# A change to a kernel

A Trainium2 kernel in raw Bass. Each change is traced through the code before it is run; then its result is given, and at the end why.

## The inputs

From the reference program:

~~~python
D_MODEL = 1024
BATCH = 1
SEQ = 1024
DEPTH = 2
DEC_BATCH = 1
DEC_SEQ = 64
PAST_LEN = 128
CHUNK = 64
PLE_DIM = 256
ALPHA = (2 * DEPTH) ** 0.25
BETA = (8 * DEPTH) ** -0.25
NORM_EPS = 1e-5
A_WIDTH = D_MODEL // 2
A_BLOCKS = 8
A_BLOCK_DIM = A_WIDTH // A_BLOCKS
A_CONV = 4
A_C = 8.0
B_HEADS = 4
B_HEAD_DIM = 128
B_WIDTH = B_HEADS * B_HEAD_DIM
B_CONV = 4
C_HEAD_DIM = 64
C_WIDTH = D_MODEL // 2
C_HEADS = C_WIDTH // C_HEAD_DIM
C_DECAY_LORA = 64
C_AAA_LORA = 64
C_GATE_LORA = 128
C_LNX_EPS = 64e-5
C_PROJ = 3 * C_WIDTH + C_DECAY_LORA + C_AAA_LORA + C_GATE_LORA
D_HEADS = 4
D_Q_LORA = 384
D_KV_LORA = 256
D_NOPE = 128
D_ROPE = 64
D_V = 128
D_WIDTH = D_HEADS * D_V
D_PROJ = D_Q_LORA + D_KV_LORA + D_ROPE
MLA_SCALE = (D_NOPE + D_ROPE) ** -0.5
ROPE_THETA = 10000.0
Q_BLOCK = 128
D_FF = 2816
FFN_CONV = 3
IN0 = 2 * A_WIDTH + 4 * B_WIDTH + 2 * B_HEADS
IN1 = C_PROJ + D_PROJ
kernel_name = 'hybrid_streaming_encoder_step'
~~~

The reference program's inputs, by name, type and shape:

~~~text
x_prompt: float32 [1, 1024, 1024]
x_sample: float32 [1, 64, 1024]
state_a_conv: float32 [1, 3, 512]
state_a_h: float32 [1, 512]
state_b_conv: float32 [1, 3, 1536]
state_b_s: float32 [1, 4, 128, 128]
state_c_shift: float32 [1, 1, 1792]
state_c_s: float32 [1, 8, 64, 64]
cache_d_ckv: float32 [1, 128, 256]
cache_d_krope: float32 [1, 128, 64]
state_ffn_conv: float32 [2, 1, 2, 5632]
p_prompt: float32 [2, 1, 1024, 256]
p_sample: float32 [2, 1, 64, 256]
w_in0: float32 [1024, 3080]
a_conv_w: float32 [4, 512]
a_conv_b: float32 [512]
a_w_r: float32 [8, 64, 64]
a_b_r: float32 [512]
a_w_i: float32 [8, 64, 64]
a_b_i: float32 [512]
a_lambda: float32 [512]
b_conv_w: float32 [4, 1536]
b_a_log: float32 [4]
b_dt_bias: float32 [4]
b_norm_g: float32 [128]
w_out0: float32 [1024, 1024]
w_in1: float32 [1024, 2496]
c_mu: float32 [1792]
c_w0: float32 [512]
c_w2: float32 [64, 512]
c_a0: float32 [512]
c_a2: float32 [64, 512]
c_g2: float32 [128, 512]
c_k_k: float32 [512]
c_k_a: float32 [512]
c_r_k: float32 [8, 64]
c_lnx_g: float32 [512]
c_lnx_b: float32 [512]
d_qa_g: float32 [384]
d_w_qb: float32 [384, 768]
d_kva_g: float32 [256]
d_w_kvb: float32 [256, 1024]
w_out1: float32 [1024, 1024]
ln_mix_g: float32 [2, 1024]
ln_mix_b: float32 [2, 1024]
ffn_w_up: float32 [2, 1024, 5632]
ffn_conv_w: float32 [2, 3, 5632]
ffn_conv_b: float32 [2, 5632]
ffn_w_down: float32 [2, 2816, 1024]
ln_ffn_g: float32 [2, 1024]
ln_ffn_b: float32 [2, 1024]
ple_w_gate: float32 [2, 1024, 1024]
ple_b_gate: float32 [2, 1024]
ple_w_proj: float32 [2, 256, 1024]
~~~

## The kernel

This version passes the check below. Parts that the changes do not touch are left out, as marked.

~~~python
def _np():
    import numpy as np
    return np
def column_plan():
    names = [("a_conv_w0", 4), ("a_conv_w1", 4), ("a_conv_w2", 4), ("a_conv_w3", 4)]
    plan, at = {}, 0
    for name, n in [("conv0_w0", 16), ("conv0_w1", 16), ("conv0_w2", 16), ("conv0_w3", 16), ("conv0_b", 16),
                    ("a_b_r", 4), ("a_b_i", 4), ("a_lambda", 4), ("b_norm_g", 1), ("c_mu", 14), ("c_w0", 4), ("c_a0", 4),
                    ("c_k_k", 4), ("c_k_a", 4), ("c_r_k", 4), ("c_lnx_g", 4), ("c_lnx_b", 4), ("d_qa_g", 3), ("d_kva_g", 2)]:
        plan[name] = at
        at += n
    for layer in range(2):
# ... lines 13 to 18 left out
    plan, at = {}, 0
# ... lines 20 to 27 left out
    plan, at = {}, 0
# ... lines 29 to 33 left out
def lay_out(inp):
# ... lines 35 to 37 left out
    def tokens(sample, prompt):
        n = sample.shape[1]
        t = np.zeros((n, NT), f32)
# ... lines 41 to 43 left out
    def unit(w):
        k, m = w.shape
        u = w.reshape(k // 128, 128, m // 128, 128).transpose(1, 2, 0, 3).reshape(128, -1)
        out = np.zeros((128, 1024), f32)
# ... lines 48 to 74 left out
    w1 = a["w_in1"]
    full(w1[:, :1792])
    full(w1[:, 1792:2432])
    full(np.concatenate([w1[:, 2432:2496], w1[:, 2432:2496]], 1))
# ... lines 79 to 94 left out
    columns = np.zeros((128, ncol), f32)
# ... lines 96 to 114 left out
    small = np.zeros((128, nsmall), f32)
# ... lines 116 to 126 left out
    swap = np.zeros((128, 128), f32)
# ... lines 128 to 133 left out
    w_gates = np.zeros((128, 2, 4, 128), f32)
# ... lines 135 to 146 left out
    pos = np.zeros(NT, f32)
# ... lines 148 to 178 left out
    for at in (3, 0):
        out.append(rows(conv[:, 0:4], at, 3))
    for at in (1, 0):
        out.append(rows(h, at, 1)[0])
    for at in (3, 0):
# ... lines 184 to 186 left out
    for at in (1, 0):
# ... lines 188 to 193 left out
    for at in (2, 0):
        out.append(np.stack([rows(f[:, i * 44:(i + 1) * 44], at, 2) for i in range(2)]))
    return tuple(out)
def build(nc, io, NU):
# ... lines 198 to 212 left out
    with ctx:
# ... lines 214 to 232 left out
        def at(name, shape, offset, dt=F32):
            assert offset % 32 == 0
            n = 4
            for x in shape[1:]:
                n *= x
            assert offset + n <= SLAB, (name, offset + n, SLAB)
            return nc.alloc_sbuf_tensor_at(name, shape, dt, offset=base + offset)
# ... lines 240 to 265 left out
        PH, PL = at("PH", [128, 2, NT], AR + 18 * TILE, F32R), at("PL", [128, 2, NT], AR + 20 * TILE, F32R)
# ... lines 267 to 311 left out
        CIN = both("CIN", 24, 64)
        A_B, B_B, K_B, V_B, LM_B, W_B, TA_B, AK_B, BT_B, KT_B, VT_B = [both(x, 4, 128) for x in (
            "A_B", "B_B", "K_B", "V_B", "LM_B", "W_B", "TA_B", "AK_B", "BT_B", "KT_B", "VT_B")]
# ... lines 315 to 318 left out
        TT_B, U_B, X_S, U_S = V_B, K_B, W_S, B_S
        ZEROED = [x[p] for x in (A_B, B_B, K_B, V_B, LM_B, W_B, AK_B, BT_B, KT_B, VT_B) for p in range(2)] + [MB]
# ... lines 321 to 390 left out
        c_in, c_pe, c_act, c_dve, c_pool = [[sem("%s%d" % (x, p)) for p in range(2)] for x in (
            "c_in", "c_pe", "c_act", "c_dve", "c_pool")]
        x_hi, x_lo, x_out, y_out = sem("x_hi"), sem("x_lo"), sem("x_out"), sem("y_out")
        OUT_UNIT, OUT_PART = (24, 108 + 26), (0, 72 + 5)
        def up_unit(l, g):
            return OUT_UNIT[l] + 8 + 6 * g - 2
        def down_unit(l, g):
            return OUT_UNIT[l] + 8 + 6 * g + 8
        class Stages:
            def __init__(self, *names):
                self.index = {n: k + 1 for k, n in enumerate(names)}
                self.count = len(names)
            def at(self, i, name):
                return i * self.count + self.index[name] + 1
            def before(self, i):
                return i * self.count + 1
        LEVELS = 7
        G_PE = Stages("rows", "gram", "qk", "k_turned", "v_turned", "m_turned",
                      *[x + str(l) for l in range(1, 7) for x in ("w", "tt", "ta")][:-1], "ks", "v_new", "o", "s")
        G_DVE = Stages("decayed", "diff", "lower", "qk", "q_in", "m0", "t0", "m1",
                       *[x for l in range(1, 6) for x in ("tt%d" % l, "ta%d" % l, "m%d" % (l + 1))], "tt6", "r", "s")
        def level_mask(l):
            return small("level", 128, 128 * l)
        G_ACT = Stages("staged", "exps", "ko", "vb", *["w%d" % l for l in range(1, 7)], "v_new", "out")
        def heads_of(x):
            if x.shape[1] == 4:
                return x.unsqueeze(2).to_broadcast([128, 4, 128])
            return x.unsqueeze(1).to_broadcast([128, 4, 128])
        def per_head(bank):
            return PS[:, bank, :].rearrange("p (h n) -> p h n", h=4)
        class Steps:
            def __init__(self, eng, s):
                self.eng, self.sem, self.n, self.i, self.per = eng, s, 0, None, 0
            def value(self):
                return self.n if self.i is None else self.i * self.per + self.n
            def __call__(self, instruction):
                instruction.then_inc(self.sem, 1)
                self.n += 1
                self.eng.wait_ge(self.sem, self.value())
            def enter(self, i, per):
                self.i, self.per, self.start = i, per, self.n
            def leave(self, count):
                assert self.n - self.start == self.per, (self.n - self.start, self.per)
                self.n, self.i = self.start + self.per * count, None
        def banks(slot, width=BW):
            return PS[:, 4 * slot:4 * slot + 4, 0:width]
# ... lines 437 to 444 stand in the diff
                self.count = len(names)
            def at(self, j, name):
                return j[0] * self.count + (self.index[name] + self.count * j[1])
        C_PE = ChunkStages("l", "kg", "bg", "mt", "vt",
                           *[x + str(l) for l in C_LEVELS for x in (("lw", "ta", "tt") if l < 5 else ("lw", "tt"))],
                           "x", "u", "m", "o")
        C_ACT = ChunkStages("px", "pi", "bt", "kt", "vs", "vt",
                            *[x + str(l) for l in C_LEVELS for x in ("ws", "wb")[:2 - (l == 5)]], "x", "u", "o", "mb")
        C_DVE = ChunkStages("scan", "as", "bs", "kb", "rs", "lm0", "ta0", "rb", "ak", "rk", "tt0", "lm1",
                            *[x for l in C_LEVELS for x in ["tt%d" % l] + (["ta%d" % l, "lm%d" % (l + 1)] if l < 5 else [])],
                            "u", "m0", "m")
        E_PE = Stages("w", "a", "g", "norm", "bonus")
        E_ACT = Stages("w", "a", "g", "square", "ln", "inv")
# ... lines 458 to 464 stand in the diff
        def starts_set(j):
            return isinstance(j[0], int) and j == (0, 0)
        def is_first(j, p):
            return isinstance(j[0], int) and j == (0, 0) and p == 0
        def other(j, p):
            return (j[0], j[1] - 1) if p == 0 else j
        def chunk_columns(j, p):
            if is_sample(j):
                return slice(S0, S0 + 64)
            first = P0 + 64 * p + 128 * j[1]
            return slice(first, first + 64) if isinstance(j[0], int) else ds(128 * j[0] + first, 64)
        def run_chunks(eng, do):
            def together(first, j0, p0, second, j1, p1):
                for n in range(max(len(first), len(second))):
                    if n < len(second):
                        do(second[n], j1, p1)
                    if n < len(first):
                        do(first[n], j0, p0)
            for x in FIRST:
                do(x, (0, 0), 0)
            together(FIRST, (0, 0), 1, SECOND, (0, 0), 0)
            with eng.Fori(1, 8) as i:
                together(FIRST, (i, 0), 0, SECOND, (i, -1), 1)
                together(FIRST, (i, 0), 1, SECOND, (i, 0), 0)
            together(FIRST, C_SAMPLE, 0, SECOND, (0, 7), 1)
            for x in SECOND:
                do(x, C_SAMPLE, 0)
        DECAY = 0.6065306597126334
        def stacked(p, n, half):
            return PS[:, 4 * p + n, 256 * half:256 * half + 256].rearrange("p (m n) -> p m n", m=4)
        def pairs_of(x, n=64):
            return x.unsqueeze(1).to_broadcast([x.shape[0], 4, n])
        def half(h):
            return slice(64 * h, 64 * h + 64)
        PAIR_ID, PAIR_ONES = small("pair_identity", 64), small("pair_ones", 128)
        def flat(x):
            return x[:, :, :].rearrange("p m n -> p (m n)")
        def k_group(p):
            return PS[:, 4 * p + 1:4 * p + 3, 0:384]
        IN1 = 108
        D_SCALE = 192.0 ** -0.5
        STEPS = 9
        def queries(n):
            return (P0 + 128 * n if n < 8 else S0), 128
# ... lines 509 to 528 left out
        def _(sp):
# ... lines 530 to 557 left out
            for p in range(2):
                sp.wait_ge(e_out[p], 64)
            def load_tokens(p, columns):
                for first, rows_of in ((0, CROW[0:4]), (4, CROW[8:12]), (8, PROW)):
                    n = rows_of.shape[0]
                    sp.dma_start(CIN[p][:, first:first + n, :], rows_of[:, :, columns].rearrange("a p n -> p a n"))\
                      .then_inc(c_in[p], 16)
            sp.dma_start(MS[1][:, :, :], io["s_c"]).then_inc(c_state_in, 16)
            for p in range(2):
                load_tokens(p, chunk_columns((0, 0), p))
            with sp.Fori(0, 7) as i:
                for p in range(2):
                    sp.wait_ge(c_pool[p], C_POOL.at((i, 0), "v"))
                    sp.wait_ge(c_dve[p], C_DVE.at((i, 0), "rs"))
                    load_tokens(p, chunk_columns((i, 1), p))
            sp.wait_ge(c_pool[0], C_POOL.at((0, 7), "v"))
            sp.wait_ge(c_dve[0], C_DVE.at((0, 7), "rs"))
            load_tokens(0, chunk_columns(C_SAMPLE, 0))
            sp.wait_ge(c_act[0], C_ACT.at(C_SAMPLE, "mb"))
            for m in range(4):
                if m >= 2:
                    sp.wait_ge(f_dve, F_DVE.at(m - 2, "gated") - 1)
                sp.dma_start(BGL[m % 2][:, :, :], BROW.rearrange("(k m) p n -> m p k n", m=4)[m]).then_inc(f_in[m % 2], 16)
            load_units(OUT_UNIT[1] // 2 + 2, NU // 2)
            sp.wait_ge(kept_ready, 1)
            sp.dma_start(io["kept"], KEPT[:, :]).then_inc(outs_done, 16)
            sp.wait_ge(outs_done, 16)
        @block.gpsimd
        def _(pool):
            ZERO = EPS[:, 3:4]
            def zeros(h):
                return EPS[half(h), 3:4].unsqueeze(2).to_broadcast([64, 4, 64])
            pool.wait_ge(eps_set, 4)
            def split_units(first, last):
                with pool.Fori(first, last) as i:
                    for s in range(2):
                        pool.wait_ge(raw_in[s], 16 * i + 16)
                        pool.wait_ge(unit_done, 2 * i + s + 1)
                        nc.gpsimd.tensor_tensor(WHI[:, s, :], RAW[:, s, :], ZERO.to_broadcast([128, 1024]), ALU.add)\
                            .then_inc(hi_split, 1)
                        pool.wait_ge(hi_split, 2 * i + s + 1)
                        nc.gpsimd.tensor_tensor(WLO[:, s, :], RAW[:, s, :], WHI[:, s, :], ALU.subtract)\
                          .then_inc(unit_split, 1)
            split_units(0, OUT_UNIT[1] // 2 + 1)
# ... lines 602 to 611 stand in the diff
                last.then_inc(c_pool[p], 1)
# ... lines 613 to 618 stand in the diff
            split_units(OUT_UNIT[1] // 2 + 1, NU // 2)
        @block.tensor
        def _(pe):
            pe.sem_inc(unit_done, 2)
            pe.wait_ge(xl_ready, 8)
            with pe.Fori(0, 12) as i:
                for s in range(2):
                    pe.wait_ge(unit_split, 2 * i + s + 1)
                    pe.wait_ge(slot_act, 2 * i + s + 1)
                    matmul_unit(s, s, 0, 8, XH, XL).then_inc(unit_done, 1)
            pe.wait_ge(slot_act, 26)
            pe.wait_ge(ba_split, 1)
            for c in range(9):
                t0 = P0 + 128 * c if c < 8 else S0
                n = 0
                for k in range(8):
                    for x, w in ((XH, WBAH), (XL, WBAH), (XH, WBAL)):
                        last = nc.tensor.matmul(PS[:, 7, 8 * c:8 * c + 8], x[:, k, t0:t0 + 128],
                                                w[:, 8 * k:8 * k + 8], start=n == 0, stop=n == 23)
                        n += 1
            last.then_inc(ba_done, 1)
            pe.wait_ge(g_ready, 1)
            nc.tensor.matmul(PS[:, 7, 128:164], UPPER, GB[:, :], start=True, stop=True).then_inc(ba_done, 1)
            pe.wait_ge(gates_in, 16)
            for m in range(4):
                if m:
                    pe.wait_ge(rg_read, 2 * m)
                for g in range(2):
                    if g:
                        pe.wait_ge(ba_copied, 2)
                    for b in range(NB):
                        last = nc.tensor.matmul(PS[:, 4 * g + b, 0:BW], RGW[:, g, m, :],
                                                XCQ[:, m, b * BW:(b + 1) * BW], start=True, stop=True)
                    last.then_inc(rg_done, 1)
            for j in range(8):
                pe.wait_ge(sq_ready, j + 1)
                if j >= 2:
                    pe.wait_ge(norm_root, j - 1)
                for b in range(NB):
                    last = nc.tensor.matmul(PS[:, 4 * (j % 2) + b, 0:BW], ONES, RN[j % 2][:, b * BW:(b + 1) * BW],
                                            start=True, stop=True)
                last.then_inc(norm_sum, 1)
            pe.wait_ge(norm_root, 8)
            for p in range(2):
# ... lines 663 to 881 left out
                last.then_inc(a_out, 1)
            def back(i, hh, n):
                t0, nq = queries(n)
                s, g = 18 * i + 9 * hh + n, (9 * hh + n) % 2
                pe.wait_ge(a_scaled, s + 2)
                pe.wait_ge(a_hi, 2 * s + 1)
                nc.tensor.transpose(PS[:, 7, 0:nq], OB[0:nq, g, :], IDENT[0:nq, 0:nq]).then_inc(a_back, 1)
            pe.wait_ge(v_read, 10)
            order = [(hh, n) for hh in range(2) for n in range(STEPS)]
            pe.sem_inc(a_scores, 1)
            pe.sem_inc(a_turned, 1)
            pe.sem_inc(a_out, 1)
            with pe.Fori(0, 2) as i:
                scores(i, 0, 0)
                for x, (hh, n) in enumerate(order):
                    if x + 1 < len(order):
                        scores(i, *order[x + 1])
                    weigh(i, hh, n)
                    back(i, hh, n)
            def c_blocks(out, lhs, rhs, more=()):
                terms = [(lhs, rhs)] + list(more)
                for m in range(4):
                    for n, (l, r) in enumerate(terms):
                        last = nc.tensor.matmul(out[:, m, :], l[:, m, :], r if len(r.shape) == 2 else r[:, m, :],
                                                start=n == 0, stop=n == len(terms) - 1)
                return last
            def c_step(name, j, p):
                b, s = 4 * p, c_pe[p]
                level = int(name[1:]) if name[0] in "wt" else 0
                if name == "prep2":
                    pe.wait_ge(c_pool[p], C_POOL.at(j, "a"))
                    pe.wait_ge(c_dve[p], C_DVE.at(j, "bs"))
                    c_blocks(stacked(p, 0, 0), A_B[p], B_S[p]).then_inc(s, 1)
                    pe.wait_ge(c_dve[p], C_DVE.at(j, "rs"))
                    for m in range(4):
                        last = nc.tensor.matmul(k_group(p)[:, m // 2, 192 * (m % 2):192 * (m % 2) + 192], K_B[p][:, m, :],
                                                ARI[p][:, m, :], start=True, stop=True)
                    last.then_inc(s, 1)
                    pe.wait_ge(c_pool[p], C_POOL.at(j, "b"))
                    for m in range(4):
                        last = nc.tensor.matmul(per_head(b + 3)[:, m, :], B_B[p][:, m, :], ARI[p][:, m, 64:192],
                                                start=True, stop=True)
                    last.then_inc(s, 1)
                elif name == "prep3":
# ... lines 926 to 931 stand in the diff
                    c_blocks(stacked(p, 1, 0), LM_B[p], TT_S[p]).then_inc(s, 1)
                elif name[0] == "t":
                    if level < 5:
                        pe.wait_ge(c_act[p], C_ACT.at(j, "wb%d" % level))
                        by_head(b + 3, W_B[p], TA_B[p]).then_inc(s, 1)
                    else:
                        pe.wait_ge(c_act[p], C_ACT.at(j, "ws5"))
                    c_blocks(stacked(p, 2, 0), TA_B[p], W_S[p]).then_inc(s, 1)
                elif name == "carry1":
                    state = MS[is_sample(j)]
                    if is_sample(j):
                        pe.wait_ge(c_state_in, 16)
                    elif not is_first(j, p):
                        pe.wait_ge(c_dve[1 - p], C_DVE.at(other(j, p), "m"))
                    pe.wait_ge(c_act[p], C_ACT.at(j, "vt"))
                    c_blocks(stacked(p, 1, 0), A_B[p], state, [(AK_B[p], V_S[p])]).then_inc(s, 1)
                elif name == "carry2":
                    pe.wait_ge(c_act[p], C_ACT.at(j, "x"))
                    pe.wait_ge(c_dve[p], C_DVE.at(j, "tt5"))
                    c_blocks(stacked(p, 2, 0), TT_B[p], X_S[p]).then_inc(s, 1)
                elif name == "carry3":
                    pe.wait_ge(c_act[p], C_ACT.at(j, "u"))
                    c_blocks(stacked(p, 3, 0), BT_B[p], U_S[p], [(KT_B[p], V_S[p])]).then_inc(s, 1)
                    if is_sample(j):
                        pe.wait_ge(c_state_set, 1)
                    elif not is_first(j, p):
                        pe.wait_ge(c_act[1 - p], C_ACT.at(other(j, p), "mb"))
                    pe.wait_ge(c_dve[p], C_DVE.at(j, "u"))
                    c_blocks(stacked(p, 1, 0), MB, ARI[p][:, :, 64:128], [(U_B[p], RB_S[p]), (VT_B[p], RK_S[p])])\
                        .then_inc(s, 1)
            def e_product(m, use, lhs, rhs, partitions):
                for n in range(NB):
                    last = nc.tensor.matmul(PS[:, 4 * ((5 * m + use) % 2) + n, 0:BW], lhs, rhs[partitions, n * BW:(n + 1) * BW],
                                            start=True, stop=True)
                return last
            whole = slice(0, 128)
            pe.wait_ge(a_hi, 73)
            pe.wait_ge(lora_in, 16)
            pe.wait_ge(wg_ready, 2)
            for m in range(4):
                if m:
                    pe.wait_ge(e_act, E_ACT.at(m - 1, "ln") - 1)
                e_product(m, 0, LORA[0:64, 0, 128 * m:128 * m + 128], WG[:, 0, :], half(0)).then_inc(e_pe, 1)
                if m:
                    pe.wait_ge(e_dve, E_DVE.at(m - 1, "bonus") - 1)
                e_product(m, 1, LORA[64:128, 0, 128 * m:128 * m + 128], WG[:, 0, :], half(1)).then_inc(e_pe, 1)
# ... lines 978 to 985 left out
            pe.wait_ge(c_act[0], C_ACT.at(C_SAMPLE, "mb"))
# ... lines 987 to 1003 left out
        def _(act):
# ... lines 1005 to 1295 left out
            for j in range(10):
                if j < 9:
                    act.wait_ge(v_done, j + 1)
                else:
                    act.wait_ge(unit_done, IN1 + 26 + 2)
                nc.scalar.activation(VTOK[:, j, :], PS[:, j % 8, :], ACT.Copy).then_inc(v_read, 1)
            def probs(i, hh, n):
                t0, nq = queries(n)
                s, g = 18 * i + 9 * hh + n, (9 * hh + n) % 2
                nk = 256 if n == 8 else 128 * (n + 1)
                act.wait_ge(a_max, s + 1)
                act.wait_ge(a_turned, s)
                nc.scalar.activation(PB[0:nq, g, 0:nk], PS[0:nq, 2 * g:2 * g + 2, :].rearrange("p b n -> p (b n)")[:, 0:nk],
                                     ACT.Exp, scale=D_SCALE, bias=AST[g][0:nq, 0:1], accum_out=AST[g][0:nq, 1:2])\
                  .then_inc(a_probs, 1)
            def keys(i, hh, n):
                s = 18 * i + 9 * hh + n
                act.wait_ge(a_turned, s + 2)
                act.wait_ge(a_out, s + 1)
                nk = 256 if n == 8 else 128 * min(4, n + 1)
                nc.scalar.activation(PTB[:, 0:nk], PS[:, 4, 0:nk], ACT.Copy).then_inc(a_keys, 1)
            def scaled(i, hh, n):
                t0, nq = queries(n)
                s, g = 18 * i + 9 * hh + n, (9 * hh + n) % 2
                act.wait_ge(a_out, s + 2)
                act.wait_ge(a_inv, s + 1)
                own = 64 if n == 8 else 128
                nc.scalar.activation(OB[0:nq, g, :], PS[0:nq, 6, 0:128], ACT.Copy, scale=AST[g][0:nq, 2:3]).then_inc(a_scaled, 1)
                act.wait_ge(a_back, s + 1)
                nc.scalar.activation(XH[:, ds(2 * i + hh + 4, 1), t0:t0 + own].rearrange("p a n -> p (a n)"), PS[:, 7, 0:own],
                                     ACT.Copy).then_inc(a_hi, 1)
            order = [(hh, n) for hh in range(2) for n in range(STEPS)]
            with act.Fori(0, 2) as i:
                act.wait_ge(a_scores, 18 * i + 1)
                nc.scalar.activation(QRS[:, :], QR[:, ds(i, 1), :].rearrange("p a n -> p (a n)"), ACT.Copy)
                for hh in range(2):
                    nc.scalar.activation(QS[:, hh, :], QN[:, ds(2 * i + hh, 1), :].rearrange("p a n -> p (a n)"), ACT.Copy)\
                      .then_inc(q_staged, 1)
                probs(i, 0, 0)
                for x, (hh, n) in enumerate(order):
                    if x + 1 < len(order):
                        probs(i, *order[x + 1])
                    keys(i, hh, n)
                    scaled(i, hh, n)
# ... lines 1340 to 1346 stand in the diff
                elif name == "prep2":
                    act.wait_ge(c_pe[p], C_PE.at(j, "bg"))
                    act.wait_ge(c_dve[p], C_DVE.at(j, "rb"))
                    for h in range(2):
                        last = nc.scalar.activation(BT_B[p][half(h), :, half(h)], per_head(4 * p + 3)[half(h), :, 64:128],
                                                    ACT.Copy, scale=-1.0)
                    last.then_inc(s, 1)
                    act.wait_ge(c_dve[p], C_DVE.at(j, "rk"))
                    for h in range(2):
                        last = nc.scalar.activation(
                            KT_B[p][half(h), :, half(h)].rearrange("p (b m) n -> p b m n", b=2),
                            k_group(p)[half(h), :, :].rearrange("p b (m n) -> p b m n", m=2)[:, :, :, 128:192], ACT.Copy)
                    last.then_inc(s, 1)
                elif name == "prep3":
                    act.wait_ge(c_pe[p], C_PE.at(j, "vt"))
                    nc.scalar.activation(V_S[p][:, :, :], stacked(p, 2, 0), ACT.Copy).then_inc(s, 1)
                    for h in range(2):
                        last = nc.scalar.activation(VT_B[p][half(h), :, half(h)], stacked(p, 2, 0)[half(h), :, :], ACT.Copy)
                    last.then_inc(s, 1)
                elif name[0] == "w":
                    act.wait_ge(c_pe[p], C_PE.at(j, "lw%d" % level))
                    nc.scalar.activation(W_S[p][:, :, :], stacked(p, 1, 0), ACT.Copy).then_inc(s, 1)
                    if level < 5:
                        for h in range(2):
                            last = nc.scalar.activation(W_B[p][half(h), :, half(h)], stacked(p, 1, 0)[half(h), :, :], ACT.Copy)
                        last.then_inc(s, 1)
                elif name == "carry1":
                    act.wait_ge(c_pe[p], C_PE.at(j, "x"))
                    nc.scalar.activation(X_S[p][:, :, :], stacked(p, 1, 0), ACT.Copy).then_inc(s, 1)
                elif name == "carry2":
                    act.wait_ge(c_pe[p], C_PE.at(j, "u"))
                    nc.scalar.activation(U_S[p][:, :, :], stacked(p, 2, 0), ACT.Copy).then_inc(s, 1)
                elif name == "carry3":
                    if is_sample(j):
                        act.wait_ge(c_state_in, 16)
                        act.wait_ge(c_pe[1], C_PE.at((0, 7), "o"))
                        for h in range(2):
                            last = nc.scalar.activation(MB[half(h), :, half(h)], MS[1][half(h), :, :], ACT.Copy)
# ... lines 1385 to 1390 stand in the diff
                    last.then_inc(s, 1)
            act.wait_ge(a_hi, 73)
            act.wait_ge(e_wg, 16)
            nc.scalar.activation(WG[0:64, 0, :], WG[0:64, 0, :], ACT.Tanh).then_inc(wg_ready, 1)
            nc.scalar.activation(WG[:, 1, :], WG[:, 1, :], ACT.Sigmoid).then_inc(wg_ready, 1)
            for m in range(4):
                p = m % 2
                if m >= 2:
                    act.wait_ge(e_out[p], 32)
                act.wait_ge(e_pe, E_PE.at(m, "w") - 1)
                nc.scalar.activation(rows(PREP[p][:, SIGR, :]), banks((5 * m) % 2), ACT.Sigmoid, bias=col("c_w0", m))\
                  .then_inc(e_act, 1)
                act.wait_ge(e_pe, E_PE.at(m, "a") - 1)
                nc.scalar.activation(rows(PREP[p][:, KKAR, :]), banks((5 * m + 1) % 2), ACT.Sigmoid, bias=col("c_a0", m))\
                  .then_inc(e_act, 1)
                act.wait_ge(e_pe, E_PE.at(m, "g") - 1)
                nc.scalar.activation(rows(BG[p][:, GR, :]), banks((5 * m + 2) % 2), ACT.Copy).then_inc(e_act, 1)
                act.wait_ge(e_dve, E_DVE.at(m, "kk0") - 1)
                nc.scalar.activation(NORM[p][:, :], PREP[p][:, KKR, :], ACT.Square).then_inc(e_act, 1)
                act.wait_ge(e_pe, E_PE.at(m, "norm") - 1)
                nc.scalar.activation(rows(NORM[p][:, :]), banks((5 * m + 3) % 2), ACT.Ln, bias=EPS[:, 1:2]).then_inc(e_act, 1)
                act.wait_ge(e_act, E_ACT.at(m, "ln") - 1)
                nc.scalar.activation(NORM[p][:, :], NORM[p][:, :], ACT.Exp, scale=-0.5).then_inc(e_act, 1)
            act.wait_ge(c_ready, 1)
            run_chunks(act, c_step)
            def f_ln(m):
                act.wait_ge(f_var, m + 1)
                nc.scalar.activation(rows(INC[m % 2][:, :]), banks(1), ACT.Ln, bias=EPS[:, 2:3], scale=1 / 64).then_inc(f_act, 1)
                act.wait_ge(f_act, F_ACT.at(m, "ln") - 1)
                nc.scalar.activation(INC[m % 2][:, :], INC[m % 2][:, :], ACT.Exp, scale=-0.5).then_inc(f_act, 1)
                act.wait_ge(f_dve, F_DVE.at(m, "scaled") - 1)
                nc.scalar.activation(CO[:, m, :], CO[:, m, :], ACT.Identity, scale=col("c_lnx_g", m),
                                     bias=col("c_lnx_b", m)).then_inc(f_act, 1)
                act.wait_ge(f_dve, F_DVE.at(m, "gated") - 1)
                nc.scalar.activation(XH[:, m, :], CO[:, m, :], ACT.Copy).then_inc(f_act, 1)
            for m in range(4):
                act.wait_ge(f_dve, F_DVE.at(m, "centred") - 1)
                nc.scalar.activation(SQC[m % 2][:, :], CO[:, m, :], ACT.Square).then_inc(f_act, 1)
                f_ln(m)
            for n, (out, p, j) in enumerate((("s_c_p", 1, (0, 7)), ("s_c_s", 0, C_SAMPLE))):
                act.wait_ge(c_dve[p], C_DVE.at(j, "m"))
                act.dma_start(io[out], MS[n][:, :, :]).then_inc(c_state_out, 16)
            act.wait_ge(c_state_out, 32)
            act.wait_ge(f_dve, F_DVE.at(3, "lo") - 1)
# ... lines 1435 to 1441 left out
        def _(dve):
# ... lines 1443 to 1452 left out
            with dve.Fori(0, 8) as i:
                step.enter(i, 10)
                for s in range(2):
# ... lines 1456 to 1462 left out
                    for j in (1, 2):
                        step(nc.vector.scalar_tensor_tensor(y, U0[:, s, 4 - j:NT - j], col_at("conv0_w%d" % (3 - j), 2 * i + s),
                                                            y, ALU.mult, ALU.add))
                    nc.vector.scalar_tensor_tensor(y, U0[:, s, 1:NT - 3], col_at("conv0_w0", 2 * i + s), y,
                                                   ALU.mult, ALU.add).then_inc(conv_done, 1)
# ... lines 1468 to 1470 left out
            step(nc.vector.tensor_tensor(GTMP[:, 0, :].rearrange("p (c h) -> p c h", h=4), PSBA[:, :, 4:8],
                                         small("dt_bias", 36).rearrange("p (c h) -> p c h", h=4), ALU.add))
            nc.vector.scalar_tensor_tensor(GTMP[:, 1, :], GTMP[:, 0, :], -1.0, GTMP[:, 0, :], ALU.mult, ALU.max).then_inc(ba_vec, 1)
            dve.wait_ge(ba_act, 4)
            step(nc.vector.scalar_tensor_tensor(GTMP[:, 0, :], GTMP[:, 0, :], 0.0, GTMP[:, 1, :], ALU.max, ALU.add))
# ... lines 1476 to 1483 left out
            step(nc.vector.tensor_tensor(LAM[:, 0:4], LAM[:, 0:4], LAM[:, 4:8], ALU.add))
            step(nc.vector.tensor_scalar(LAM[:, 12:16], LAM[:, 0:4], 8.0, None, ALU.mult))
            nc.vector.tensor_scalar(LAM[:, 8:12], LAM[:, 0:4], -8.0, None, ALU.mult).then_inc(lam_vec, 1)
            for m in range(4):
# ... lines 1488 to 1490 left out
                step(nc.vector.tensor_scalar(MIX[0][:, :], MIX[3][:, :], 1.0, None, ALU.add))
# ... lines 1492 to 1497 left out
                step(nc.vector.tensor_tensor_scan(MIX[0][:, S0:S0 + 64], MIX[2][:, S0:S0 + 64], MIX[1][:, S0:S0 + 64],
                                                  small("h0", 1, m), ALU.mult, ALU.add))
                step(nc.vector.tensor_tensor_scan(MIX[0][:, P0:NT], MIX[2][:, P0:NT], MIX[1][:, P0:NT], 0.0,
                                                  ALU.mult, ALU.add))
# ... lines 1502 to 1552 left out
            def carry(i, p, state):
# ... lines 1554 to 1558 left out
                nc.vector.tensor_tensor(RR[p][:, :, :], RR[p][:, :, :], VB[p][:, :, :], ALU.add).then_inc(s, 1)
# ... lines 1560 to 1563 left out
                nc.vector.tensor_tensor(state[:, :, :], state[:, :, :], per_head(b + 3), ALU.add).then_inc(s, 1)
# ... lines 1565 to 1600 left out
            def norm(n):
                dve.wait_ge(ln_mean, 1 + n)
                for k in range(8):
                    nc.vector.scalar_tensor_tensor(rows(Y[:, k, :]), banks(0), -1 / 1024, rows(Y[:, k, :]),
                                                   ALU.mult, ALU.add).then_inc(ln_sub, 1)
# ... lines 1606 to 1628 left out
            def convolve(l, g, t):
# ... lines 1630 to 1636 left out
                step(nc.vector.scalar_tensor_tensor(y, u[:, 3:NT - 1], col_at("ffn_w1%d" % l, f), y, ALU.mult, ALU.add))
                nc.vector.scalar_tensor_tensor(y, u[:, 2:NT - 2], col_at("ffn_w0%d" % l, f), y, ALU.mult, ALU.add)\
# ... lines 1639 to 1649 left out
            def add_down(l, g, unit):
                for m in range(8):
# ... lines 1652 to 1655 left out
                    nc.vector.tensor_tensor(rows(Y[:, m, :]), rows(Y[:, m, :]), banks(m % 2), ALU.add)\
                      .then_inc(down_read, 1)
            def layer_end(l):
# ... lines 1659 to 1665 left out
                with dve.Fori(0, 4) as i:
                    for s in range(2):
                        dve.wait_ge(unit_done, 2 * i + s + first + 3)
                        nc.vector.scalar_tensor_tensor(
                            rows(Y[:, ds(2 * i + s, 1), :].rearrange("p a n -> p (a n)")),
                            rows(XR[:, ds(2 * i + s, 1), :].rearrange("p a n -> p (a n)")), ALPHA, banks(s),
                            ALU.mult, ALU.add).then_inc(out_read, 1)
# ... lines 1673 to 1694 left out
                with dve.Fori(0, 4) as i:
                    step.enter(i, 2)
                    for s in range(2):
# ... lines 1698 to 1703 left out
                        nc.vector.tensor_tensor(y, y, SG[s][:, :], ALU.add).then_inc(gate_added, 1)
# ... lines 1705 to 1711 left out
            with dve.Fori(0, 7) as i:
                step.enter(i, 10)
                for s in range(2):
# ... lines 1715 to 1721 left out
                    nc.vector.scalar_tensor_tensor(DX[:, s, 4:NT], DX[:, s, 4:NT], col_at("c_mu", 2 * i + s), U1[:, s, 4:NT],
                                                   ALU.mult, ALU.add).then_inc(shifted, 1)
# ... lines 1724 to 1738 left out
            def rotate(out, x, slot, tmp, done):
                step(nc.vector.tensor_tensor(rows(tmp), banks(slot), rows(ROPE[:, 1, :]), ALU.mult))
                step(nc.vector.tensor_tensor(out, x, ROPE[:, 0, :], ALU.mult))
                nc.vector.tensor_tensor(out, out, tmp, ALU.add).then_inc(done, 1)
# ... lines 1743 to 1752 left out
                s, g = 18 * i + 9 * hh + n, (9 * hh + n) % 2
                nk = 256 if n == 8 else 128 * (n + 1)
                dve.wait_ge(a_scores, s + 2)
                dve.wait_ge(a_scaled, s)
                sc = PS[0:nq, 2 * g:2 * g + 2, :].rearrange("p b n -> p (b n)")
                if n < 8:
                    step(nc.vector.memset(sc[0:64, nk - 64:nk], -1e30))
                else:
                    step(nc.vector.memset(sc[:, nk - 64:nk], -1e30))
                step(nc.vector.tensor_reduce(AST[g][0:nq, 3:4], sc[:, 0:nk], AX.X, ALU.max))
                nc.vector.tensor_scalar(AST[g][0:nq, 0:1], AST[g][0:nq, 3:4], -D_SCALE, None, ALU.mult).then_inc(a_max, 1)
            def keys2(i, hh, n):
                t0, nq = queries(n)
                s, g = 18 * i + 9 * hh + n, (9 * hh + n) % 2
                dve.wait_ge(a_probs, s + 3)
                nc.vector.reciprocal(AST[g][0:nq, 2:3], AST[g][0:nq, 1:2]).then_inc(a_inv, 1)
                if 4 <= n < 8:
                    dve.wait_ge(a_turned, s + 2)
                    dve.wait_ge(a_out, s + 1)
                    nk = 128 * (n - 3)
                    nc.vector.tensor_copy(PTB[:, 512:512 + nk], PS[:, 5, 0:nk]).then_inc(a_keys2, 1)
            def low_out(i, hh, n):
                t0, nq = queries(n)
                s = 18 * i + 9 * hh + n
                dve.wait_ge(a_hi, 2 * s + 2)
                m, own = ds(2 * i + hh + 4, 1), 64 if n == 8 else 128
                nc.vector.tensor_tensor(XL[:, m, t0:t0 + own].rearrange("p a n -> p (a n)"), PS[:, 7, 0:own],
                                        XH[:, m, t0:t0 + own].rearrange("p a n -> p (a n)"), ALU.subtract).then_inc(a_hi, 1)
            order = [(hh, n) for hh in range(2) for n in range(STEPS)]
            with dve.Fori(0, 2) as i:
                step.enter(i, 2 * 9 * 2)
                top(i, 0, 0)
                for x, (hh, n) in enumerate(order):
                    if x + 1 < len(order):
                        top(i, *order[x + 1])
                    keys2(i, hh, n)
                    low_out(i, hh, n)
            step.leave(2)
            def level_blocks(l, p):
                for h in range(2):
                    mask = SMALL[half(h), sp_["level"] + 128 * l + 64 * h:sp_["level"] + 128 * l + 64 * h + 64]
                    last = nc.vector.tensor_tensor(LM_B[p][half(h), :, half(h)], stacked(p, 0, 0)[half(h), :, :],
                                                   pairs_of(mask), ALU.mult)
                return last
            def c_step(name, j, p):
# ... lines 1798 to 1807 stand in the diff
                    for h in range(2):
                        last = nc.vector.tensor_tensor(K_B[p][half(h), :, half(h)], k[half(h), :, :],
                                                       PI_S[p][half(h), :, :], ALU.mult)
                    last.then_inc(s, 1)
                    nc.vector.tensor_tensor(ARI[p][:, :, 64:128], r, PX[p][:, :, 1:65], ALU.mult).then_inc(s, 1)
                elif name == "prep2":
                    dve.wait_ge(c_pe[p], C_PE.at(j, "l"))
                    level_blocks(0, p).then_inc(s, 1)
                    dve.wait_ge(s, C_DVE.at(j, "lm0"))
                    nc.vector.tensor_tensor(TA_B[p][:, :, :], heads_of(IDENT), LM_B[p][:, :, :], ALU.subtract).then_inc(s, 1)
                    dve.wait_ge(c_pe[p], C_PE.at(j, "bg"))
                    upper = small("pair_upper", 64)
                    nc.vector.scalar_tensor_tensor(RB_S[p][:, :, :], per_head(4 * p + 3)[:, :, 0:64], -1.0, pairs_of(upper),
                                                   ALU.mult, ALU.mult).then_inc(s, 1)
                    for h in range(2):
                        strict = small("pair_strict", 64)[half(h), :].unsqueeze(1).unsqueeze(1).to_broadcast([64, 2, 2, 64])
                        last = nc.vector.tensor_tensor(
                            AK_B[p][half(h), :, half(h)].rearrange("p (b m) n -> p b m n", b=2),
                            k_group(p)[half(h), :, :].rearrange("p b (m n) -> p b m n", m=2)[:, :, :, 0:64], strict, ALU.mult)
                    last.then_inc(s, 1)
                    nc.vector.tensor_tensor(
                        RK_S[p][:, :, :].rearrange("p (b m) n -> p b m n", b=2),
                        k_group(p).rearrange("p b (m n) -> p b m n", m=2)[:, :, :, 64:128],
                        upper.unsqueeze(1).unsqueeze(1).to_broadcast([128, 2, 2, 64]), ALU.mult).then_inc(s, 1)
                elif name == "prep3":
                    dve.wait_ge(c_pe[p], C_PE.at(j, "mt"))
                    nc.vector.tensor_tensor(TT_S[p][:, :, :], pairs_of(PAIR_ID), stacked(p, 1, 0), ALU.subtract).then_inc(s, 1)
                    dve.wait_ge(s, C_DVE.at(j, "ta0"))
                    level_blocks(1, p).then_inc(s, 1)
                elif name == "t5":
                    dve.wait_ge(c_pe[p], C_PE.at(j, "tt5"))
                    for h in range(2):
                        last = nc.vector.tensor_tensor(TT_B[p][half(h), :, half(h)], TT_S[p][half(h), :, :],
                                                       stacked(p, 2, 0)[half(h), :, :], ALU.subtract)
                    last.then_inc(s, 1)
                elif name[0] == "t":
                    dve.wait_ge(c_pe[p], C_PE.at(j, "tt%d" % level))
                    nc.vector.tensor_tensor(TT_S[p][:, :, :], TT_S[p][:, :, :], stacked(p, 2, 0), ALU.subtract).then_inc(s, 1)
                    nc.vector.tensor_tensor(TA_B[p][:, :, :], TA_B[p][:, :, :], per_head(4 * p + 3), ALU.subtract).then_inc(s, 1)
                    level_blocks(level + 1, p).then_inc(s, 1)
                elif name == "carry2":
                    dve.wait_ge(c_act[p], C_ACT.at(j, "u"))
                    for h in range(2):
                        last = nc.vector.tensor_copy(U_B[p][half(h), :, half(h)], U_S[p][half(h), :, :])
                    last.then_inc(s, 1)
                elif name == "carry3":
# ... lines 1854 to 1857 left out
                    if not is_first(j, p):
                        dve.wait_ge(c_act[1 - p], C_ACT.at(other(j, p), "mb"))
                    nc.vector.tensor_tensor(state[:, :, :], state[:, :, :], stacked(p, 3, 0), ALU.add).then_inc(s, 1)
# ... lines 1861 to 1864 left out
            for m in range(4):
# ... lines 1866 to 1873 left out
                nc.vector.scalar_tensor_tensor(k2, kka, -1.0, k, ALU.add, ALU.mult).then_inc(e_dve, 1)
                dve.wait_ge(e_dve, E_DVE.at(m, "k2a") - 1)
                nc.vector.scalar_tensor_tensor(k2, k2, col("c_k_a", m), k, ALU.mult, ALU.add).then_inc(e_dve, 1)
# ... lines 1877 to 1898 left out
            for m in range(4):
                o = CO[:, m, :]
                dve.wait_ge(f_mean, m + 1)
                nc.vector.scalar_tensor_tensor(rows(o), banks(0), -1 / 64, rows(o), ALU.mult, ALU.add).then_inc(f_dve, 1)
# ... lines 1903 to 1906 left out
                nc.vector.tensor_tensor(o, o, BGL[m % 2][:, BONUSR, :], ALU.add).then_inc(f_dve, 1)
# ... lines 1908 to 1930 left out
~~~

## The check

Each version is built for the chip and then run in the instruction-level simulator with its race detector on. The run must end, and the outputs must be finite and agree with the reference within bounds. A version can fail by a data race, a semaphore race, a deadlock, NaN or inf, wrong values, a read of memory that it has not written, or a refusal by the build. The simulator fills memory that was never written with NaN and refuses most reads of bytes that still belong to an earlier tile.

## Change 1, to the kernel above

~~~diff
--- before.py
+++ after.py
@@ -437,8 +437,8 @@
         def rows(x, width=BW):
             return x.rearrange("p (b n) -> p b n", n=width)
         C_LEVELS = range(1, 6)
-        FIRST = ["prep1", "prep2", "prep3", "w1", "t1", "w2", "t2", "w3"]
-        SECOND = ["t3", "w4", "t4", "w5", "t5", "carry1", "carry2", "carry3"]
+        FIRST = ["prep0", "prep1", "prep2", "prep3", "w1", "t1", "w2", "t2", "w3"]
+        SECOND = ["t3", "w4", "t4", "w5", "t5", "carry1", "carry2", "carry3", "carry4"]
         class ChunkStages:
             def __init__(self, *names):
                 self.index = {n: k + 1 for k, n in enumerate(names)}
@@ -458,7 +458,7 @@
         E_DVE = Stages("kk0", "k2a", "k2", "kk", "b", "rkk", "bonus")
         F_ACT = Stages("square", "ln", "inv", "affine", "hi")
         F_DVE = Stages("centred", "scaled", "plus", "gated", "lo")
-        C_POOL = ChunkStages("v", "a", "b")
+        C_POOL = ChunkStages("a", "b", "v")
         C_SAMPLE = (0, 8)
         def is_sample(j):
             return isinstance(j[0], int) and j == C_SAMPLE
@@ -602,10 +602,6 @@
             def c_step(name, j, p):
                 if name != "prep1":
                     return
-                pool.wait_ge(c_act[p], C_ACT.at(j, "px"))
-                for h in range(2):
-                    last = nc.gpsimd.tensor_tensor(V_B[p][half(h), :, half(h)], CIN[p][half(h), 4:8, :], zeros(h), ALU.add)
-                last.then_inc(c_pool[p], 1)
                 pool.wait_ge(c_dve[p], C_DVE.at(j, "as"))
                 for h in range(2):
                     last = nc.gpsimd.tensor_tensor(A_B[p][half(h), :, half(h)], ARI[p][half(h), :, 0:64], zeros(h), ALU.add)
@@ -613,6 +609,9 @@
                 pool.wait_ge(c_dve[p], C_DVE.at(j, "bs"))
                 for h in range(2):
                     last = nc.gpsimd.tensor_tensor(B_B[p][half(h), :, half(h)], B_S[p][half(h), :, :], zeros(h), ALU.add)
+                last.then_inc(c_pool[p], 1)
+                for h in range(2):
+                    last = nc.gpsimd.tensor_tensor(V_B[p][half(h), :, half(h)], CIN[p][half(h), 4:8, :], zeros(h), ALU.add)
                 last.then_inc(c_pool[p], 1)
             pool.wait_ge(c_ready, 1)
             run_chunks(pool, c_step)
@@ -926,6 +925,7 @@
                     pe.wait_ge(c_act[p], C_ACT.at(j, "kt"))
                     pe.wait_ge(c_dve[p], C_DVE.at(j, "rk"))
                     c_blocks(stacked(p, 1, 0), LM_B[p], PAIR_ID).then_inc(s, 1)
+                    pe.wait_ge(c_pool[p], C_POOL.at(j, "v"))
                     c_blocks(stacked(p, 2, 0), V_B[p], PAIR_ID).then_inc(s, 1)
                 elif name[0] == "w":
                     pe.wait_ge(c_dve[p], C_DVE.at(j, "lm%d" % level))
@@ -1340,7 +1340,7 @@
             def c_step(name, j, p):
                 s = c_act[p]
                 level = int(name[1:]) if name[0] in "wt" else 0
-                if name == "prep1":
+                if name == "prep0":
                     act.wait_ge(c_dve[p], C_DVE.at(j, "scan"))
                     nc.scalar.activation(PX[p][:, :, 1:65], CIN[p][:, 12:16, :], ACT.Exp, scale=-DECAY).then_inc(s, 1)
                     nc.scalar.activation(PI_S[p][:, :, :], CIN[p][:, 12:16, :], ACT.Exp, scale=DECAY).then_inc(s, 1)
@@ -1385,6 +1385,7 @@
                         last.then_inc(c_state_set, 1)
                     act.wait_ge(c_pe[p], C_PE.at(j, "o"))
                     nc.scalar.activation(CO[:, :, chunk_columns(j, p)], stacked(p, 1, 0), ACT.Copy).then_inc(s, 1)
+                elif name == "carry4":
                     act.wait_ge(c_dve[p], C_DVE.at(j, "m"))
                     for h in range(2):
                         last = nc.scalar.activation(MB[half(h), :, half(h)], MS[is_sample(j)][half(h), :, :], ACT.Copy)
@@ -1798,10 +1799,11 @@
                 s = c_dve[p]
                 level = int(name[1:]) if name[0] in "wt" else 0
                 r, k, kk, kka = [CIN[p][:, n:n + 4, :] for n in (0, 8, 16, 20)]
-                if name == "prep1":
+                if name == "prep0":
                     dve.wait_ge(c_in[p], 48 * j[0] + 48 + 48 * j[1])
                     decay = CIN[p][:, 12:16, :].rearrange("p m n -> p (m n)")
                     nc.vector.tensor_tensor_scan(decay, RUN[:, :], decay, 0.0, ALU.mult, ALU.add).then_inc(s, 1)
+                elif name == "prep1":
                     dve.wait_ge(c_act[p], C_ACT.at(j, "pi"))
                     nc.vector.tensor_tensor(ARI[p][:, :, 0:64], kk, PX[p][:, :, 0:64], ALU.mult).then_inc(s, 1)
                     nc.vector.tensor_tensor(B_S[p][:, :, :], kka, PI_S[p][:, :, :], ALU.mult).then_inc(s, 1)
~~~

### Trace

1. The hunks in order.
   - Stage lists: `FIRST` gains "prep0" in front, `SECOND` gains "carry4" at the end; both now hold 9 names.
   - `C_POOL` order changes from v, a, b to a, b, v.
   - Pool `prep1`: the V_B copy moves last and loses its wait on c_act "px".
   - PE `prep3`: a wait on c_pool "v" is added before the V_B product into bank 4p+2.
   - ACT: "px"/"pi" (PX, PI_S) move to prep0.
   - ACT: "mb" (the MB copy) moves to carry4.
   - DVE: the "scan" on CIN rows 12:16 moves to prep0; as, bs, kb and rs stay in prep1.

2. New stage names in each engine. PE receives "prep0" and "carry4": its branches test equality or first letters "w" and "t", and neither name matches. Pool returns unless the name is "prep1". ACT has no "prep1" branch now and falls through. DVE matches "prep0" and shows no branch for "carry4". `level` is 0 for both new names, since "p" and "c" are not in "wt".

3. Increment order against the tables. C_ACT lists px, pi, bt, kt, vs, vt, ..., x, u, o, mb. Emission per parity is prep0 (px, pi), prep2, prep3, the w stages, carry1 to carry4 (o, then mb), so the order matches. C_DVE starts scan, as, bs, kb, rs, lm0; prep0 gives scan and prep1 gives the next four. C_POOL emits a, b, v. With count 3, chunk (0,0) has a=1, b=2, v=3; (4,0) has 13, 14, 15; the sample (0,8) has 25, 26, 27. Each semaphore still has one incrementing engine.

4. Does the interleave reorder one parity against itself? `together` pairs FIRST of one parity with SECOND of the other. For p=0: FIRST (0,0), SECOND (0,0) beside FIRST (0,0) of p=1, then FIRST (1,0) in trip i=1, and so on to the sample. SECOND of a chunk always ends on each engine before FIRST of that parity's next chunk. Pairing is now t3 with prep0, w4 with prep1, t4 with prep2, w5 with prep3, t5 with w1, carry1 with t1, carry2 with w2, carry3 with t2, carry4 with w3. Per-parity order is intact.

5. The removed pool wait on px: what did it cover? First, CIN being loaded. The new V copy follows `pool.wait_ge(c_dve[p], C_DVE.at(j, "as"))` and the one on "bs"; DVE reached those after its c_in wait, so the DMA has landed. Second, V_B doubles as TT_B, which PE reads in the previous chunk's carry2. DVE "as" waits for ACT "pi" of this chunk, and ACT issued that only after its previous `C_PE.at(j, "u")` wait. That read is therefore finished before the overwrite.

6. Readers of the moved V_B. PE "vt" reads it and now waits for "v" itself; formerly v was implied by "a". The later TT_B write in DVE t5 waits for PE "tt5", issued after "vt". Pool halves h=0 and h=1 carry one increment on h=1. The Trainium skill's GPSIMD page says an instruction completes when all eight cores report, idle ones included, and each Q7 starts the next instruction as soon as it finishes its share of the one before; h=1 completing thus covers h=0.

7. Can SP reload CIN too early? It waits for pool "v" and DVE "rs". "v" at 3 now implies a and b as well. Rows 12:16 are read by ACT px and pi, which DVE "as" waited for; rs follows. Rows 0:4, 8:12 and 16:24 are read by DVE up to rs. Rows 4:8 are read by the V copy. Every reader is covered.

8. PX and PI_S overwritten earlier in the sequence? ACT px of the next chunk waits for that chunk's scan, which DVE issues after its previous carry3 of the same parity; the PX and PI_S users of the old chunk precede it. The Trainium skill says VectorE's queue is strict FIFO, so the scan's count also follows those reads. Lines 1854 to 1857 are left out, but they lie in that earlier carry3.

9. PSUM banks. PE "kg" writes 4p+1 and 4p+2 after DVE rs. Bank 4p+1 last held "o", which ACT copied to CO before the next px, and rs depends on pi. "bg" writes 4p+3 after pool "b", hence after the scan, behind DVE's previous read of stacked(p, 3, 0). The new PE wait sits between mt (bank 4p+1) and vt (bank 4p+2); vt follows the waits on "kt" and "rk", so both k_group readers are done. Banks of the other parity are separate.

10. MB and MS, shared between parities. carry4 writes MB after ACT's own wait on PE "o" in carry3, so that chunk's reader is done. The other parity's PE carry3 waits `C_ACT.at(other(j, p), "mb")`. DVE's add into state also waits for that mb, so the MS read in carry4 is protected at the printed add. For the sample, ACT writes MB after carry4 of (0,7) on the same queue, and after the wait on PE "o" of (0,7); PE waits c_state_set. The later o copy of the sample precedes its own mb.

11. Could the delayed mb make a cycle? In a step, ACT carry4 waits DVE "m" from carry3, which needs PE "m" in carry3 and the mb of the chunk before, whose carry4 lies in the preceding `together`. FIRST stages wait on no other parity. ACT w3 after carry4 waits PE lw3, which needs DVE lm3 from t2, issued after DVE's carry3; nothing there needs ACT w3. Within prep: scan, px/pi, as/bs/kb/rs, pool a/b/v, PE l/kg/bg, DVE, ACT bt/kt, PE mt/vt. The graph is acyclic. In the last loop, sample SECOND waits only for earlier work.

12. Legality. No operand changed shape, dtype or memory; Pool still touches SBUF only. Stage-name lookups "v", "a", "b" all exist.

13. Weighing. No fault emerged. The riskiest new access is the late V copy into V_B, aliased with TT_B; `pe.wait_ge(c_pool[p], C_POOL.at(j, "v"))` closes its reader and the as/pi/u chain closes the earlier reader. Forecast: the version should pass.

Verdict before the run: it passes the check (chance of passing: 93 in 100).

### Result

The version passed the check.

## Why change 1 passed

A near version failed with a data race:

~~~text
RaceCondition: Single-core race (core 0)
READ(V_B0_163) without proper synchronization with prior op WRITE(V_B0_163) which is Pool instruction #349, but this READ is only synchronized with Pool instructions through #348.
Prior Instruction I-397 :  PL TensorTensor out=[dt.float32@V_B0_163_set:[[512, 64], [128, 4], [1, 64]]] in=[dt.float32@CIN0_155_set+256:[[1536, 64], [1, 256]], dt.float32@EPS_set+3:[[4, 64], [0, 4], [0, 64]]] op=AluOpType.add 
[cut]
~~~

From that version to this one:

~~~diff
--- before.py
+++ after.py
@@ -603,5 +603,4 @@
                 if name != "prep1":
                     return
-                pool.wait_ge(c_act[p], C_ACT.at(j, "px"))
                 pool.wait_ge(c_dve[p], C_DVE.at(j, "as"))
                 for h in range(2):
@@ -927,4 +926,5 @@
                     pe.wait_ge(c_dve[p], C_DVE.at(j, "rk"))
                     c_blocks(stacked(p, 1, 0), LM_B[p], PAIR_ID).then_inc(s, 1)
+                    pe.wait_ge(c_pool[p], C_POOL.at(j, "v"))
                     c_blocks(stacked(p, 2, 0), V_B[p], PAIR_ID).then_inc(s, 1)
                 elif name[0] == "w":
~~~

The place most easily broken is the V copy. It now comes last in Pool's `prep1`, and `C_POOL = ChunkStages("a", "b", "v")` makes its count the third of the chunk. In the first chunk a=1, b=2, v=3.

Of Pool's counts, PE's `prep2` waits only for "a" and "b", which no longer imply "v". Its `prep3` waits for ACT "kt" and DVE "rk" say nothing about the V copy either. The line that orders the read is `pe.wait_ge(c_pool[p], C_POOL.at(j, "v"))`, directly before `c_blocks(stacked(p, 2, 0), V_B[p], PAIR_ID)`.

The near version lacked that line. The message names a READ of `V_B0_163` against a WRITE by Pool instruction #349, synchronized only through #348. I-397 is the copy from `CIN0_155_set+256`, where `CIN[p]` rows 4:8 start, and its output carries no offset, so it is the h=0 half. #348 is likely the last B_B copy, the one that raises "b". The message does not print the reading instruction; the PE product over `V_B[p]` is the likely one.

The rule: after a compute instruction's write, a read on another engine needs a wait, direct or through other engines, for a count raised by the write itself or by a later compute instruction or drain of the writing engine, or a draining barrier between the two. In the kernel before the change, "v" came first in Pool's order, so PE's wait for "a" covered it.

On a chip. No chip run of this version is shown, and a pass in the simulator leaves that open.

The trace in hindsight. The forecast was right. Step 6 decided it: "PE "vt" reads it and now waits for "v" itself; formerly v was implied by "a"". The near version's race confirms that this wait is needed. Recounted: both lists hold 9 names, chunk (4,0) gives 13, 14, 15 and the sample gives 25, 26, 27. The nine pairings of step 4 agree with the two lists. 

Step 8 names lines 1854 to 1857 as left out, but rests on the printed order of DVE's stages. The pass shows no deadlock, which agrees with step 11, and no reported race on MB, which agrees with step 10.

To carry over. When a producer's copy is moved later among steps that share one semaphore, find each consumer that was covered by a wait on a later count, and check that its waits still cover the moved step's own count or a later one.
